# A change to a kernel

A Trainium2 kernel in raw Bass. Each change is traced through the code before it is run; then its result is given, and at the end why.

## The inputs

From the reference program:

~~~python
D_MODEL = 2048
BATCH = 1
SEQ = 256
DEPTH = 1
RMS_EPS = 1e-6
ATTN_HEADS = 16
ATTN_HEAD_DIM = 128
Q_LORA = 512
KV_LORA = 256
IDX_HEADS = 16
IDX_DIM = 64
INDEX_TOPK = 256
Q_BLOCK = 128
SSM_EXPAND = 2
SSM_INNER = SSM_EXPAND * D_MODEL
SSM_HEAD_DIM = 64
SSM_HEADS = SSM_INNER // SSM_HEAD_DIM
SSM_GROUPS = 8
SSM_HEADS_PER_GROUP = SSM_HEADS // SSM_GROUPS
SSM_STATE = 128
SSM_CONV = 4
SSM_CONV_DIM = SSM_INNER + 2 * SSM_GROUPS * SSM_STATE
SSM_CHUNK = 256
PEER_HEADS = 8
PEER_NKEYS = 128
PEER_EXPERTS = PEER_NKEYS * PEER_NKEYS
PEER_KEY_DIM = 128
PEER_TOPK = 16
PEER_BLOCK = 128
IN_WIDTHS = (Q_LORA, KV_LORA, IDX_DIM, IDX_HEADS, SSM_INNER, SSM_CONV_DIM, SSM_HEADS, D_MODEL, D_MODEL)
IN_WIDTH = sum(IN_WIDTHS)
IN_OFFSETS = tuple(int(o) for o in np.cumsum(IN_WIDTHS)[:-1])
kernel_name = "hybrid_dsa_mamba2_peer_block"
_drawn_inputs = setup_inputs
def setup_inputs(seed: int = 0) -> dict:
    key = jax.random.key(seed)
    ks = jax.random.split(key, 26)
    L = DEPTH
    f32 = jnp.float32
    def nrm(k, shape, fan_in):
        return jax.random.normal(k, shape, f32) * (fan_in ** -0.5)
    def gain(k, n):
        return 1.0 + 0.02 * jax.random.normal(k, (L, n), f32)
    dt0 = jnp.exp(jax.random.uniform(ks[13], (L, SSM_HEADS), f32, minval=float(np.log(1e-3)), maxval=float(np.log(1e-1))))
    return {
        "x": jax.random.normal(ks[0], (BATCH, SEQ, D_MODEL), f32),
        "g_norm1": gain(ks[1], D_MODEL),
        "w_in": nrm(ks[2], (L, D_MODEL, IN_WIDTH), D_MODEL),
        "g_cq": gain(ks[3], Q_LORA),
        "g_ckv": gain(ks[4], KV_LORA),
        "w_uq": nrm(ks[5], (L, Q_LORA, ATTN_HEADS * ATTN_HEAD_DIM), Q_LORA),
        "w_ukv": nrm(ks[6], (L, KV_LORA, ATTN_HEADS * 2 * ATTN_HEAD_DIM), KV_LORA),
        "g_qn": gain(ks[7], ATTN_HEAD_DIM),
        "g_kn": gain(ks[8], ATTN_HEAD_DIM),
        "w_iq": nrm(ks[9], (L, Q_LORA, IDX_HEADS * IDX_DIM), Q_LORA),
        "w_o_attn": nrm(ks[10], (L, ATTN_HEADS * ATTN_HEAD_DIM, D_MODEL), ATTN_HEADS * ATTN_HEAD_DIM),
        "conv_w": nrm(ks[11], (L, SSM_CONV, SSM_CONV_DIM), SSM_CONV),
        "conv_b": 0.02 * jax.random.normal(ks[12], (L, SSM_CONV_DIM), f32),
        "dt_bias": dt0 + jnp.log(-jnp.expm1(-dt0)),
        "a_log": jnp.log(jax.random.uniform(ks[14], (L, SSM_HEADS), f32, minval=1.0, maxval=16.0)),
        "d_skip": 1.0 + 0.1 * jax.random.normal(ks[15], (L, SSM_HEADS), f32),
        "g_ssm": gain(ks[16], SSM_INNER),
        "w_o_ssm": nrm(ks[17], (L, SSM_INNER, D_MODEL), SSM_INNER),
        "w_out": nrm(ks[18], (L, D_MODEL, D_MODEL), D_MODEL),
        "g_norm2": gain(ks[19], D_MODEL),
        "w_peer_q": nrm(ks[20], (L, D_MODEL, PEER_HEADS * 2 * PEER_KEY_DIM), D_MODEL),
        "peer_keys": nrm(ks[21], (L, PEER_HEADS, 2, PEER_NKEYS, PEER_KEY_DIM), PEER_KEY_DIM),
        "peer_u": nrm(ks[22], (L, PEER_EXPERTS, D_MODEL), D_MODEL),
        "peer_v": nrm(ks[23], (L, PEER_EXPERTS, D_MODEL), PEER_HEADS),
    }
def setup_inputs(seed=0):
    import zlib
    import numpy as np
    out = dict(_drawn_inputs(seed))
    spreads = {}
    factors = {'g_cq': 3.142,
     'g_ckv': 5.605,
     'g_qn': 6.281,
     'g_kn': 7.519,
     'g_ssm': 16.726,
     'conv_b': 3.958,
     'g_norm2': 7.468}
    for name, (base, spread) in spreads.items():
        noise = np.random.default_rng([zlib.crc32(name.encode()), seed]).standard_normal(out[name].shape)
        drawn = base * np.exp(spread * noise) if base else spread * noise
        out[name] = __import__('jax').numpy.asarray(drawn.astype(out[name].dtype))
    for name, factor in factors.items():
        out[name] = (out[name] * factor).astype(out[name].dtype)
    return out
~~~

## The kernel

This version passes the check below. Parts that the changes do not touch are left out, as marked.

~~~python
from contextlib import ExitStack
import concourse.bass as bass
from concourse import mybir
ALU = mybir.AluOpType
ACT = mybir.ActivationFunctionType
AX = mybir.AxisListType
F32 = mybir.dt.float32
F32R = mybir.dt.float32r
I32 = mybir.dt.int32
U32 = mybir.dt.uint32
P = 128
BANK = 512
PIECE_KC = 2
RING = 4
AHEAD = RING - 1
U_RING = 4
V_RING = 8
GROUP = 32
NEG = -1.0e30
FAR = 3.0e38
TAKEN = -3.4e38
EPS = 1e-6
RSQRT_MAGIC = float(0x5F3759DF)
class Steps:
    def __init__(self, eng, sem):
        self.eng, self.sem, self.n, self.offset = eng, sem, 0, 0
    def mark(self, instruction):
        instruction.then_inc(self.sem, 1)
        self.n += 1
        return self.n
    def wait(self, n=None):
        self.eng.wait_ge(self.sem, self.offset + (self.n if n is None else n))
    def wait_apart(self, passed):
        self.wait()
        self.eng.sem_inc(passed, 1)
    def enter(self, index, per_trip, first=0):
        self.n -= first * per_trip
        self.start, self.per = self.n, per_trip
        self.offset, self.first = index * per_trip, first
    def leave(self, trips):
        assert self.n - self.start == self.per, (self.n - self.start, self.per)
        self.n, self.offset = self.start + self.per * (trips + self.first), 0
def hybrid_block(nc, x, g_norm1, w_in, g_cq, g_ckv, w_uq, w_ukv, g_qn, g_kn, w_iq, w_o_attn,
                 conv_w, conv_b, dt_bias, a_log, d_skip, g_ssm, w_o_ssm, w_out,
                 g_norm2, w_peer_q, peer_keys, peer_u, peer_v, out):
    T, D = x.shape[1], x.shape[2]
    NT = T // P
    KC = D // P
    QL, KVL = g_cq.shape[1], g_ckv.shape[1]
    HD = g_qn.shape[1]
    HEADS = w_uq.shape[2] // HD
    IDXH = 16
    IDXD = w_iq.shape[2] // IDXH
    TOPK = T // 4
    SH = dt_bias.shape[1]
    INNER = g_ssm.shape[1]
    SG = 8
    GH = SH // SG
    SHD = INNER // SH
    CONVD = conv_w.shape[2]
    CC = CONVD // P
    XC = INNER // P
    TAPS = conv_w.shape[1]
    PH = peer_keys.shape[1]
    NK = peer_keys.shape[3]
    PK = 16
# ... lines 67 to 76 left out
    KP = KC // PIECE_KC
# ... lines 78 to 81 left out
    J = 4
    J_P = 2 + 2 + KP
    n_ya = n_attn + (J - 1) * J_P + 4
    n_ssm = n_ya + 4 * KP
    YA_EARLY = 2 * (J - 1)
    YA_ORDER = [(b, k) for ks in (range(YA_EARLY), range(YA_EARLY, KP)) for b in range(2) for k in ks]
    YA_ORDER += [(b, k) for b in (2, 3) for k in range(KP)]
    G_P = 4 * KP
# ... lines 90 to 94 left out
    def width_of(at):
        return BANK if at.per or at.k >= n_idx else (QL, IN2)[(at.k - n_first) // KP]
    top = [(nc.sbuf_base + 63) // 64 * 64]
    most = [0]
    def sb(name, shape, dtype=F32):
        size = 4
        for s in shape[1:]:
            size *= s
        t = nc.alloc_sbuf_tensor_at(name, shape, dtype, offset=top[0])
        top[0] += (size + 31) // 32 * 32
        most[0] = max(most[0], top[0])
        return t
# ... lines 107 to 115 left out
    COLS = 5 * CC + KC + XC + (QL + KVL) // P + 2 + KC
# ... lines 117 to 201 left out
    cum_dram = nc.dram_tensor("cum_dram", (SG, GH * T), F32, kind="Internal").ap()
    UNITS = NT * PH
# ... lines 204 to 207 left out
    top[0] = r_keys
    h2 = sb("h2", [P, NT, D])
    keys_t = sb("keys_t", [P, 2 * PH, NK])
    r_late = top[0]
    top[0] = r_bc
    gain2 = sb("gain2", [P, D])
    sq2 = sb("sq2", [P, NT, BANK])
    top[0] -= 4 * NT * BANK
    qp = sb("qp", [P, 2, 4, T])
    top[0] = r_after_bc
    q_act_hi = sb("q_act_hi", [P, KC, T], F32R)
    q_act_lo = sb("q_act_lo", [P, KC, T], F32R)
    sc_first = sb("sc_first", [P, 2 * PH, NK])
    top_v = sb("top_v", [P, 2, 2, PK])
    top_i = sb("top_i", [P, 2, 2, PK], U32)
    top_f = sb("top_f", [P, 2, 2, PK])
    pair_i = sb("pair_i", [P, 2, PK], U32)
    pair_hl = sb("pair_hl", [P, 2, 2, PK], U32)
    pair_f = sb("pair_f", [P, 2, 2, PK])
    block_ident = sb("block_ident", [P, GROUP])
    part = sb("part", [P, 2, 2, PK])
    pair_v = sb("pair_v", [P, 8, PK])
    g_max = sb("g_max", [P, UNITS])
    g_sum = sb("g_sum", [P, UNITS])
    g_inv = sb("g_inv", [P, UNITS])
    eid = sb("eid", [P, UNITS, PK], U32)
    gate = sb("gate", [P, UNITS, PK])
    dots = sb("dots", [P, 2, PK])
    gelu_s = sb("gelu_s", [P, 2, PK // 4, 4])
    share_s = sb("share_s", [P, 2, PK // 4, 4])
    gm_s = sb("gm_s", [P, 2, PK // 4, 4])
    assert top[0] <= r_after_y
    top[0] = r_late
    sc = [sc_first, sb("sc_last", [P, 2 * PH, NK])]
    v_eid = sb("v_eid", [P, UNITS, PK // 4, 4], U32)
    weight = sb("weight", [P, 2, PK // 4, 4, GROUP])
    top[0] = r_ident_end
    cand = sb("cand", [P, 2, PK, PK])
    pick = sb("pick", [P, 2, PK, PK])
    assert top[0] <= r_consts
    top[0] = r_act
    u_slots = sb("u_slots", [P, U_RING, D])
    r_v = top[0]
    v_slots = sb("v_slots", [P, V_RING, D])
    assert r_v == r_act + 2 * KC * T * 4 and 2 * D * 4 == RING * PIECE_KC * BANK * 4
    assert U_RING * D * 4 <= 2 * KC * T * 4
    assert top[0] <= r_after_bc and most[0] <= nc.sbuf_usable_end, most[0]
    with ExitStack() as ctx:
        def sem(name):
            return ctx.enter_context(nc.semaphore(name))
        acc = [ctx.enter_context(nc.psum_tensor(f"acc{i}", [P, 2, BANK], F32)) for i in "AB"]
        A, B = acc
        small = ctx.enter_context(nc.psum_tensor("small", [P, 2, BANK], F32))
        pair_d = ctx.enter_context(nc.psum_tensor("pair_d", [P, 2, BANK], F32))
        raw_landed = [sem(f"raw_landed{i}") for i in range(RING)]
        hi_split = sem("hi_split")
        lo_split = sem("lo_split")
        w_used = sem("w_used")
        acc_free_act = sem("acc_free_act")
        acc_free_dve = sem("acc_free_dve")
        small_full = sem("small_full")
        small_free_act = sem("small_free_act")
        small_free_dve = sem("small_free_dve")
        turned_hi = sem("turned_hi")
        rows_landed = sem("rows_landed")
        x_landed = [sem(f"x_landed{t}") for t in range(NT)]
        steps_landed = sem("steps_landed")
        consts = sem("consts")
        pool_step = sem("pool_step")
        dve_step = sem("dve_step")
        dve_passed = sem("dve_passed")
        pool_passed = sem("pool_passed")
        x_squared = sem("x_squared")
        x_rstd = sem("x_rstd")
# ... lines 282 to 327 left out
        v_landed = [sem(f"v_landed{i}") for i in range(V_RING)]
# ... lines 329 to 335 left out
        merged = sem("merged")
        summed = sem("summed")
        stored = sem("stored")
        U_turn_x = 1
        S0_dve = 1 + 8
        U_first = 9
        U_idx = U_first + 4
        U_cum = U_idx + IDXH
        U_attn = U_cum + 1
        J_AD = 3
        J_U, J_ACT, J_DVE = 12, 4, 8
        sf_act_j, sf_dve_j = IDXH, U_first + 4 + 1
        U_ssm = U_attn + J * J_U
        G_U, G_ACT, G_DVE = 4, 2, 2
        sf_act_g, sf_dve_g = sf_act_j + J * J_ACT, sf_dve_j + J * J_DVE
        U_late = U_ssm + SG * G_U
        sf_act_l, sf_dve_l = sf_act_g + SG * G_ACT, sf_dve_g + SG * G_DVE
        T_j = 8 + 3
        T_g = T_j + J * 2
        T_l = T_g + SG * 2
        af_dve_j, af_act_j = 4, 2
        af_dve_y, af_act_y = af_dve_j + J * J_AD - 1, af_act_j + 3 * J
        af_dve_g, af_act_g = af_dve_y, af_act_y + 4
        af_dve_l, af_act_l = af_dve_g + 5 * SG, af_act_g + 2 * SG
        N_CONSTS = 3
        CQ_AT = (4, 5)
        BC0_AT = (4, 9, 14)
        POOL_SPLITS = KP + 3
        FIRST_TOP = KP
        TOP_TICKS = 6
        X1_AT = (4, 5)
        SCORES_AT = 0
        LEAD = PK + 3
        def top_units(u):
            return range(2 * u, 2 * u + 2) if u < 8 else range(0)
        V_IN_U = PK * (UNITS - 1)
        FIRST_V_AT = (PK - 3, PK - 1)
        V_PAIRS = V_IN_U - 4
        def v_ring(n):
            return n if n < V_IN_U else n - U_RING
        def v_groups(n):
            return n // 4 + 1 if n < V_PAIRS else V_PAIRS // 4 + (n - V_PAIRS) // 2 + 1
        def v_freed(r):
            return v_groups(r if r < V_IN_U else r + U_RING)
        def v_slot(n):
            if V_IN_U <= n < V_IN_U + U_RING:
                return u_slots[:, n - V_IN_U, :]
            return v_slots[:, v_ring(n) % V_RING, :]
        def v_landing(n):
            if V_IN_U <= n < V_IN_U + U_RING:
                return u_landed[n - V_IN_U], (PK * UNITS // U_RING + 1) * 16
            return v_landed[v_ring(n) % V_RING], (v_ring(n) // V_RING + 1) * 16
        def gate_loads(trips, k):
            gates = range(2 * KP, 3 * KP)
            return (trips * sum(m % RING == k % RING for m in gates)
                    + sum(m % RING == k % RING and m <= k for m in gates))
        class At:
            def __init__(self, k, index=0, per=0):
                self.k, self.index, self.per = k, index, per
            def plus(self, n):
                return At(self.k + n, self.index, self.per)
            def count(self, add=0):
                return self.index * self.per + (self.k + add) if self.per else self.k + add
            def landed(self):
                loads, per = self.k // RING + 1, self.per // RING
                loads += min(max(self.k // RING + 1 - KP // RING, 0), KP // RING)
                if self.per == G_P:
                    trip, k = divmod(self.k - n_ssm, G_P)
                    loads += gate_loads(trip, k)
                    per += gate_loads(1, 0)
                elif self.k >= n_wout:
                    loads += gate_loads(SG, 0)
                return self.index * (per * 16) + loads * 16 if self.per else loads * 16
        sq_flat = sq[:, :, :].rearrange("p a b -> p (a b)")
        def chan(ps, c):
            return ps[:, c // 2, c % 2 * T:(c % 2 + 1) * T]
        def done(eng, at):
            eng.wait_ge(w_used, at.count(1))
        block = ctx.enter_context(nc.Block())
        @block.sync
        def _(sp):
            for t in range(NT):
                sp.dma_start(x_sb[:, t, :], x[0, t * P:(t + 1) * P, :]).then_inc(x_landed[t], 16)
            def piece(n, local, w, row0, col0, width=BANK):
                slot = local % RING
                if not (isinstance(n, int) and n < RING):
                    sp.wait_ge(lo_split, n - RING + 1)
                src = w[0, bass.ds(row0, PIECE_KC * P), bass.ds(col0, width)]
                sp.dma_start(w_raw[:, slot, :, 0:width],
                             src.rearrange("(k p) n -> p k n", p=P)).then_inc(raw_landed[slot], 16)
            def full_block(n, local, w, col0, width=BANK):
                for j in range(KP):
                    piece(n + j, local + j, w, j * PIECE_KC * P, col0, width)
            def gate_block(n, local, g):
                for j in range(KP):
                    slot = (local + j) % RING
                    sp.wait_ge(lo_split, n + j - RING + 1)
                    half = BANK // 2
                    for b in range(2):
                        src = w_in[0, j * PIECE_KC * P:(j + 1) * PIECE_KC * P,
                                   bass.ds(g * half + (c_gate + b * D), half)]
                        sp.dma_start(w_raw[:, slot, :, b * half:(b + 1) * half],
                                     src.rearrange("(k p) n -> p k n", p=P)).then_inc(raw_landed[slot], 16)
# ... lines 439 to 450 left out
            full_block(n_bc0, 0, w_in, c_bc)
            def trip(j, last=False):
                n = j * J_P + n_attn
                for k in range(2):
                    piece(n + k, k, w_uq, k * PIECE_KC * P, j * BANK)
                for k in range(2):
                    piece(n + 2 + k, 2 + k, w_ukv, 0, j * (2 * BANK) + k * BANK)
                if not last:
                    full_block(n + 4, 4, w_in, j * BANK + (c_bc + BANK))
# ... lines 460 to 484 left out
        def _(pool):
            steps = Steps(pool, pool_step)
            def select(t, pattern, base, channel, fill):
                steps.wait()
                return pool.affine_select(out=t, in_=t, pattern=pattern, compare_op=ALU.is_ge, fill=fill,
                                          base=base, channel_multiplier=channel)
# ... lines 491 to 496 left out
            steps.mark(pool.iota(iota_i[:, :], pattern=[[1, PK]], base=0, channel_multiplier=0))
            steps.wait()
            steps.mark(pool.affine_select(out=ident[:, :], in_=ident[:, :], compare_op=ALU.not_equal, fill=1.0,
                                          base=0, pattern=[[-1, P]], channel_multiplier=1))
# ... lines 501 to 507 left out
            steps.mark(pool.tensor_copy(iota16[:, :], iota_i[:, :]))
            steps.wait()
            for i, t in enumerate((tri, ones, ones)):
                pool.tensor_copy(cum_rhs0[:, i, :], t[:, :]).then_inc(consts, 1)
# ... lines 512 to 520 left out
            with pool.Fori(0, J - 1) as j:
                pool.wait_ge(acc_free_dve, j * J_AD + af_dve_j)
                pool.tensor_copy(conv_g[:, :, :], taps[:, :, bass.ds(j * 4 + (XC + 4), 4)]).then_inc(conv_g_ready, 1)
            pool.wait_ge(steps_landed, 48)
            pool.wait_ge(da_lo, 1)
            pool.wait_ge(small_free_dve, sf_dve_j)
            steps.mark(pool.tensor_copy(per_head[:, 4, :], steps_bc[:, 2, :]))
            steps.wait()
            pool.wait_ge(conv_act, 4)
            pool.wait_ge(acc_free_act, af_act_g)
# ... lines 531 to 533 left out
            with pool.Fori(0, SG) as g:
                pool.wait_ge(small_free_dve, g * G_DVE + sf_dve_g)
                pool.dma_start(cum_row[:, :, :].rearrange("p h t -> p (h t)"),
                               cum_dram[bass.ds(g, 1), :].broadcast_to([P, GH * T])).then_inc(cum_landed, 16)
                pool.tensor_copy(conv_g[:, :, :], taps[:, :, bass.ds(g * 4, 4)]).then_inc(group_ready, 1)
                pool.tensor_copy(bc_g[:, :, :], bc_pairs[:, :, bass.ds(g, 1), :].rearrange("p k g t -> p k (g t)")).then_inc(group_ready, 1)
                pool.tensor_copy(per_head_g[:, :, :], per_head[:, :, bass.ds(g * GH, GH)]).then_inc(group_ready, 1)
                pool.tensor_copy(gain_g[:, :], columns[:, bass.ds(g * 4 + (5 * CC + KC), 4)]).then_inc(group_ready, 1)
                pool.wait_ge(group_ready, g * 4 + 4)
                pool.wait_ge(small_free_act, g * G_ACT + (sf_act_g + G_ACT))
                for t in range(NT):
                    pool.tensor_tensor(y_skip[:, t, :].rearrange("p (h c) -> p h c", c=SHD),
                                       x_tok[:, t, :].rearrange("p (h c) -> p h c", c=SHD),
                                       per_head_g[:, 4, :].unsqueeze(2).broadcast_to([P, GH, SHD]),
                                       ALU.mult).then_inc(skip_ready, 1)
                pool.wait_ge(acc_free_act, g * 2 + (af_act_g + 2))
                ya_cols = ya[:, :, bass.ds(g * (BANK // 2), BANK // 2)]
                pool.tensor_tensor(ya_cols, ya_cols, gate_a[:, :, :], ALU.mult).then_inc(gated_a, 1)
            pool.wait_ge(gated_a, SG)
            for d in range(4):
                cols = slice(d * BANK, (d + 1) * BANK)
                pool.wait_ge(acc_free_dve, af_dve_l - 4 + d + 1)
                steps.mark(pool.tensor_tensor(yb[:, :, cols], yb[:, :, cols], gate_b[:, :, cols], ALU.mult))
                steps.wait()
                pool.tensor_tensor(ya[:, :, cols], ya[:, :, cols], yb[:, :, cols], ALU.add).then_inc(mixed, 1)
            pool.wait_ge(small_free_dve, sf_dve_l)
            pool.wait_ge(acc_free_dve, af_dve_l)
            for t in range(NT):
                pool.dma_start(x1[:, t, :], x[0, t * P:(t + 1) * P, :]).then_inc(late_landed[0], 16)
            pool.dma_start(keys[:, :, :], peer_keys[0].rearrange("h c k d -> k (h c) d")).then_inc(late_landed[1], 16)
            pool.dma_start(gain2[:, :], g_norm2[0:1, :].broadcast_to([P, D])).then_inc(late_landed[2], 16)
            def gather_u(u, k):
                n = PK * u + k
                if n >= U_RING:
                    pool.wait_ge(u_free, n - U_RING + 1)
                    pool.sem_inc(pool_passed, 1)
                pool.indirect_dma_start(u_slots[:, n % U_RING, :], None, peer_u[0],
                                        bass.IndirectOffsetOnAxis(ap=eid[:, u, k:k + 1], axis=0)
                                        ).then_inc(u_landed[n % U_RING], 16)
            def gather_v(n):
                u, m = n // PK, n % PK
                if n < 2:
                    pool.wait_ge(lo_split, n_all - 2 * (1 - n))
                elif n < 6:
                    pool.wait_ge(w_used, n_all - 2 * (1 - n % 2))
                elif n < V_RING:
                    pool.wait_ge(h2_ready, NT)
                    pool.wait_ge(small_full, U_late + 20 + 4 * NT)
                if V_IN_U <= n < V_IN_U + U_RING:
                    pool.wait_ge(u_free, PK * UNITS - U_RING + n - V_IN_U + 1)
                    pool.sem_inc(pool_passed, 1)
                elif n >= V_RING:
                    pool.wait_ge(v_free, v_freed(v_ring(n) - V_RING))
                    pool.sem_inc(pool_passed, 1)
                pool.indirect_dma_start(v_slot(n), None, peer_v[0],
                                        bass.IndirectOffsetOnAxis(ap=v_eid[:, u, m // 4, m % 4:m % 4 + 1], axis=0)
                                        ).then_inc(v_landing(n)[0], 16)
            pool.wait_ge(w_used, n_pq)
            def next_u(n):
                if n % PK == 0:
                    pool.wait_ge(unit_ids, n // PK + 1)
                gather_u(n // PK, n % PK)
            for n in range(PK):
                if n in FIRST_V_AT:
                    v = FIRST_V_AT.index(n)
                    if v == 0:
                        pool.wait_ge(v_ids, 1)
                    gather_v(v)
                next_u(n)
            sent = PK
            for n in range(len(FIRST_V_AT), PK * UNITS):
                ahead = 0 if n < 4 else n + PK - 3 if n < V_RING else n + min(LEAD + 1, PK - 3 + (n - V_RING) // 2)
                for k in range(sent, min(ahead, PK * UNITS)):
                    next_u(k)
                sent = max(sent, ahead)
                if n % PK == 0:
                    pool.wait_ge(v_ids, n // PK + 1)
                if not V_IN_U <= n < V_IN_U + U_RING:
                    gather_v(n)
                if V_IN_U - U_RING <= n < V_IN_U:
                    if n == V_IN_U - U_RING:
                        pool.wait_ge(v_ids, UNITS)
                    gather_v(n + U_RING)
        @block.scalar
        def _(act):
            def split(at):
                slot = at.k % RING
                act.wait_ge(raw_landed[slot], at.landed())
                if at.per or at.k >= RING:
                    act.wait_ge(w_used, at.count(1 - RING))
                w = width_of(at)
                act.activation(w_hi[:, slot, :, 0:w], w_raw[:, slot, :, 0:w], ACT.Copy).then_inc(hi_split, 1)
            def tick(at):
                if at.per or at.k + AHEAD < n_all:
                    split(at.plus(AHEAD))
            def full(u):
                act.wait_ge(small_full, u + 1)
            def turn_hi(u, bank, dst, gain, first):
                full(u)
                for i in range(2):
                    ins = act.activation(dst[:, first + i, :], small[:, bank, i * T:(i + 1) * T], ACT.Copy,
                                         scale=1.0 if gain is None else gain[:, first + i:first + i + 1])
                ins.then_inc(turned_hi, 1)
            def vec(i, row, v):
                n = v.shape[0]
                act.dma_start(rows[row:row + n, i, :], v).then_inc(rows_landed, 16)
            def by_rows(v):
                return v.rearrange("a (c p) -> (a c) p", p=P)
# ... lines 642 to 654 left out
            def x1_turn(r):
                if r % 2 == 0:
                    d = r // 2
                    act.wait_ge(acc_free_dve, af_dve_l + d + 1)
                    for t in range(NT):
                        act.activation(sq2[:, t, :], x1[:, t, d * BANK:(d + 1) * BANK], ACT.Square,
                                       accum_out=ss[:, 8 + 4 * t + d:9 + 4 * t + d]).then_inc(x1_squared, 1)
                turn_hi(U_late + 12 + r, r % 2, q_act_hi, g2, 2 * r)
# ... lines 663 to 713 left out
            def bias_bc(first, ready):
                act.wait_ge(conv_g_ready, ready)
                for c in range(4):
                    o = bc_t[:, c, :] if isinstance(first, int) else bc_t[:, bass.ds(first + c, 1), :].rearrange("p c t -> p (c t)")
                    act.activation(o, chan(pair_d, c), ACT.Identity, bias=conv_g[:, TAPS, c:c + 1],
                                   scale=conv_g[:, TAPS - 1, c:c + 1]).then_inc(conv_biased, 1)
# ... lines 720 to 725 left out
            q_gain, k_gain = columns[:, c_cqg + 6:c_cqg + 7], columns[:, c_cqg + 7:c_cqg + 8]
            def trip(j, last=False):
                def at(k):
                    return At(n_attn + (J - 1) * J_P + k) if last else At(n_attn + k, j, J_P)
                def use(k):
                    return j * J_U + (U_attn + k)
# ... lines 732 to 791 left out
                def at(k):
                    return At(n_ssm + k, g, G_P)
                def use(k):
                    return g * G_U + (U_ssm + k)
                def exps(first, n):
                    for i in range(first, first + n):
                        act.wait_ge(delayed, g * GH + (i + 1))
                        act.activation(mix_t[:, i, :], mix_t[:, i, :], ACT.Exp).then_inc(decayed, 1)
# ... lines 800 to 857 left out
            def unit_softmax(u):
                act.wait_ge(top_ready, u + 1)
                act.activation(gate[:, u, :], pair_v[:, u % 8, :], ACT.Exp, bias=g_max[:, u:u + 1],
                               accum_out=g_sum[:, u:u + 1]).then_inc(gate_exp, 1)
            def spread_ids(u):
                act.wait_ge(unit_ids, u + 1)
                for g in range(4):
                    for i in range(4):
                        ins = act.activation(v_eid[i * GROUP:(i + 1) * GROUP, u, :, g],
                                             eid[g * GROUP:(g + 1) * GROUP, u, 4 * i:4 * i + 4], ACT.Copy)
                ins.then_inc(v_ids, 1)
            def query_scores(b):
                for t in range(NT):
                    full(U_late + 20 + NT * b + t)
                    act.activation(sc[t][:, 4 * b:4 * b + 4, :].rearrange("p c k -> p (c k)"),
                                   small[:, t, :], ACT.Copy, scale=rstd[:, t:t + 1]).then_inc(small_free_act, 1)
# ... lines 874 to 892 left out
            def spread_blocks():
                for g in range(4):
                    for i in range(4):
                        yield slice(i * GROUP, (i + 1) * GROUP), slice(g * GROUP, (g + 1) * GROUP), g, slice(4 * i, 4 * i + 4)
            def spread_gates(u):
                act.wait_ge(scaled, u + 1)
                if u >= 2:
                    act.wait_ge(weighed, u - 1)
                for lanes, tokens, g, picks in spread_blocks():
                    act.activation(gm_s[lanes, u % 2, :, g], gate[tokens, u, picks], ACT.Copy)
            def unit_gelu(u):
                if u:
                    spread_gates(u)
                act.wait_ge(u_free, PK * (u + 1))
                for lanes, tokens, g, picks in spread_blocks():
                    ins = act.activation(gelu_s[lanes, u % 2, :, g], dots[tokens, u % 2, picks], ACT.Gelu)
                ins.then_inc(gelued, 1)
                if u == 0:
                    spread_ids(1)
                for v in top_units(u + 1):
                    unit_softmax(v)
                    spread_ids(v)
# ... lines 915 to 922 left out
        def _(dve):
            steps = Steps(dve, dve_step)
            def split(at):
                slot = at.k % RING
                dve.wait_ge(hi_split, at.count(1))
                w = width_of(at)
                dve.tensor_tensor(w_lo[:, slot, :, 0:w], w_raw[:, slot, :, 0:w], w_hi[:, slot, :, 0:w].bitcast(F32),
                                  ALU.subtract).then_inc(lo_split, 1)
            def tick(at):
                if at.per or at.k + AHEAD < n_all:
                    split(at.plus(AHEAD))
            def step(instruction):
                steps.mark(instruction)
                steps.wait()
            def rsqrt(n, width):
                v, y, a, i = rq_v[:, 0:n], rstd[:, 0:n], rq_a[:, 0:n], rq_i[:, 0:n]
                step(dve.tensor_scalar(v, ss[:, 0:n], 1.0 / width, EPS, ALU.mult, ALU.add))
                step(dve.tensor_scalar(i, v.bitcast(I32), 1, None, ALU.logical_shift_right))
                step(dve.tensor_scalar(y.bitcast(I32), i, -1.0, RSQRT_MAGIC, ALU.mult, ALU.add))
                for _ in range(3):
                    step(dve.scalar_tensor_tensor(a, y, -0.5, y, ALU.mult, ALU.mult))
                    step(dve.tensor_tensor(a, a, v, ALU.mult))
                    step(dve.scalar_tensor_tensor(y, a, 1.5, y, ALU.add, ALU.mult))
            RSQRT_STEPS = 3 + 3 * 3
            def conv_taps(acc_sb, ps, biased, first=None):
                dve.wait_ge(conv_biased, biased)
                for back in range(1, TAPS):
# ... lines 950 to 958 left out
                    if back < TAPS - 1:
                        steps.wait()
                ins.then_inc(acc_free_dve, 1)
            CONV_STEPS = 4 * (TAPS - 2)
            def turn_lo(count, bank, hi, lo, gain, first):
                dve.wait_ge(turned_hi, count)
                for i in range(2):
                    ins = dve.scalar_tensor_tensor(
                        lo[:, first + i, :], small[:, bank, i * T:(i + 1) * T],
                        1.0 if gain is None else gain[:, first + i:first + i + 1],
                        hi[:, first + i, :].bitcast(F32), ALU.mult, ALU.subtract)
                ins.then_inc(small_free_dve, 1)
# ... lines 971 to 986 left out
            for n in range(2 * KP + 1):
# ... lines 988 to 999 left out
                if n == 2 * KP - 1:
# ... lines 1001 to 1011 left out
                    for t in range(NT):
                        steps.mark(dve.tensor_tensor(sp[:, 0, t * SH:(t + 1) * SH], B[:, t, IN2 - SH:IN2], steps_bc[:, 0, :], ALU.add))
                    steps.wait()
                    dve.tensor_scalar(sp[:, 1, :], sp[:, 0, :], -1.0, None, ALU.mult).then_inc(acc_free_dve, 1)
                    dve.wait_ge(acc_free_dve, 3)
                    dve.tensor_tensor(sp[:, 1, :], sp[:, 1, :], sp[:, 0, :], ALU.min).then_inc(sp_in, 1)
            for b in range(2):
                dve.wait_ge(acc_free_act, b + 1)
# ... lines 1020 to 1086 left out
            for k in range(2):
                tick(At(n_attn + k))
            def trip(j, last=False):
                def at(k):
                    return At(n_attn + (J - 1) * J_P + k) if last else At(n_attn + k, j, J_P)
                def use(k):
                    return j * J_U + (U_attn + k)
                if not last:
                    steps.enter(j, RSQRT_STEPS + 1 + 4 * 2 + 4 + CONV_STEPS)
                dve.wait_ge(squared, j * 5 + (2 * NT + 1))
                dve.tensor_reduce(ss[:, 0:8], sq[:, :, :], AX.X, ALU.add).then_inc(sq_used, 1)
                tick(at(2))
                tick(at(3))
                dve.wait_ge(squared, j * 5 + (2 * NT + 5))
                dve.tensor_reduce(ss[:, 8:16], sq[:, :, :], AX.X, ALU.add).then_inc(sq_used, 1)
                dve.wait_ge(sq_used, j * 2 + 2)
                rsqrt(16, HD)
# ... lines 1104 to 1109 left out
                for k in range(4, 8):
                    tick(at(k))
                steps.wait()
                def copy_turned(h):
                    dve.wait_ge(small_full, use(8 + h) + 1)
                    dve.tensor_copy(prob_t[:, h % 2, :], small[:, h % 2, 0:3 * P]).then_inc(small_free_dve, 1)
                for pair in range(2):
                    for h in (2 * pair, 2 * pair + 1):
# ... lines 1118 to 1124 left out
                        for t, (a, b) in enumerate(((0, P), (P, 3 * P))):
                            steps.mark(dve.tensor_reduce(row_max[:, h, t:t + 1], prob[:, h, a:b], AX.X, ALU.max))
                        steps.wait()
                        dve.tensor_scalar(row_max[:, h, :], row_max[:, h, :], -1.0, None, ALU.mult).then_inc(masked, 1)
                    tick(at(8 + pair))
# ... lines 1130 to 1158 left out
            with dve.Fori(0, SG) as g:
                def at(k):
                    return At(n_ssm + k, g, G_P)
                steps.enter(g, CONV_STEPS + RSQRT_STEPS)
                def delays(first, n):
                    for i in range(first, first + n):
                        dve.scalar_tensor_tensor(mix_t[:, i, 0:2 * P], cum_row[:, i, :], per_head_g[:, 0, i:i + 1],
                                                 past[:, 0:2 * P], ALU.add, ALU.min)
                        dve.scalar_tensor_tensor(mix_t[:, i, 2 * P:3 * P], cum_row[:, i, P:2 * P],
                                                 per_head_g[:, 1, i:i + 1], past[:, 2 * P:3 * P],
                                                 ALU.add, ALU.min).then_inc(delayed, 1)
                for k in range(KP):
                    tick(at(k))
# ... lines 1172 to 1197 left out
                for t in range(NT):
                    dve.wait_ge(skip_ready, g * NT + (t + 1))
                    dve.tensor_tensor(y_skip[:, t, :], y_skip[:, t, :], pair_d[:, t, :], ALU.add).then_inc(y_taken, 1)
                for t in range(NT):
                    dve.wait_ge(y_taken, g * NT + (t + 1))
# ... lines 1203 to 1217 left out
                for d in range(4):
# ... lines 1219 to 1222 left out
                    dve.tensor_tensor(yb[:, :, d * BANK:(d + 1) * BANK], yb[:, :, d * BANK:(d + 1) * BANK],
                                      ps[:, :, :], ALU.add).then_inc(acc_free_dve, 1)
                    if d < 2:
                        tick(at(3 * KP + 2 * d + 3))
                steps.leave(SG)
            def x1_turn(r):
                turn_lo(T_l + 8 + r + 1, r % 2, q_act_hi, q_act_lo, columns[:, COLS - KC:COLS], 2 * r)
            for r in range(2):
                turn_lo(T_l + r + 1, r % 2, act_hi, act_lo, None, 2 * r)
            for n in range(4 * KP):
# ... lines 1233 to 1238 left out
                if k == KP - 1:
# ... lines 1240 to 1243 left out
                    dve.tensor_tensor(x1[:, :, cols], x1[:, :, cols], (A, B)[b % 2][:, :, :],
                                      ALU.add).then_inc(acc_free_dve, 1)
            def top_experts(units, between):
                t, h, n = units[0] // PH, units[0] % PH, len(units)
                now = slice(units[0] % 8, units[0] % 8 + n)
                all_units = slice(units[0], units[0] + n)
                def wait():
                    steps.wait_apart(dve_passed)
                def best16(k, vals, idxs, tables):
                    e = slice(8 * k, 8 * k + 8)
                    for v, tb in zip(vals, tables):
                        steps.mark(dve.max(v[:, e], tb))
                    wait()
                    for v, ix, tb in zip(vals, idxs, tables):
                        steps.mark(dve.max_index(ix[:, e], v[:, e], tb))
                        if k == 0:
                            steps.mark(dve.match_replace(tb, v[:, e], tb, TAKEN))
                keys_of = [(u, c) for u in range(n) for c in range(2)]
                dve.wait_ge(small_free_act, sf_act_l + 4 + NT * ((h + n - 1) // 2) + t + 1)
                for k in range(2):
                    best16(k, [top_v[:, u, c, :] for u, c in keys_of], [top_i[:, u, c, :] for u, c in keys_of],
                           [sc[t][:, 2 * (h + u) + c, :] for u, c in keys_of])
                    between()
                    wait()
                steps.mark(dve.tensor_copy(top_f[:, 0:n, :, :], top_i[:, 0:n, :, :]))
                steps.mark(dve.tensor_tensor(cand[:, 0:n, :, :],
                                             top_v[:, 0:n, 0, :].unsqueeze(3).broadcast_to([P, n, PK, PK]),
                                             top_v[:, 0:n, 1, :].unsqueeze(2).broadcast_to([P, n, PK, PK]), ALU.add))
                wait()
                for k in range(2):
                    best16(k, [pair_v[:, u % 8, :] for u in units], [pair_i[:, u, :] for u in range(n)],
                           [cand[:, u, :, :].rearrange("p i j -> p (i j)") for u in range(n)])
                    between()
                    wait()
                dve.tensor_scalar(g_max[:, all_units], pair_v[:, now, 0], -1.0, None, ALU.mult).then_inc(top_ready, n)
                steps.mark(dve.tensor_scalar(pair_hl[:, 0:n, 0, :], pair_i[:, 0:n, :], 4, None, ALU.logical_shift_right))
                steps.mark(dve.tensor_scalar(pair_hl[:, 0:n, 1, :], pair_i[:, 0:n, :], PK - 1, None, ALU.bitwise_and))
                wait()
                steps.mark(dve.tensor_copy(pair_f[:, 0:n, :, :], pair_hl[:, 0:n, :, :]))
                between()
                wait()
                for u in range(n):
                    steps.mark(dve.tensor_tensor((cand, pick)[u][:, :, :, :],
                                                 pair_f[:, u, :, :].unsqueeze(3).broadcast_to([P, 2, PK, PK]),
                                                 iota16[:, :].unsqueeze(1).unsqueeze(1).broadcast_to([P, 2, PK, PK]),
                                                 ALU.is_equal))
                wait()
                for u in range(n):
                    steps.mark(dve.tensor_tensor((cand, pick)[u][:, :, :, :], (cand, pick)[u][:, :, :, :],
                                                 top_f[:, u, :, :].unsqueeze(2).broadcast_to([P, 2, PK, PK]), ALU.mult))
                wait()
                for u in range(n):
                    for c in range(2):
                        steps.mark(dve.tensor_reduce(part[:, c, u, :], (cand, pick)[u][:, c, :, :], AX.X, ALU.add))
                between()
                wait()
                dve.scalar_tensor_tensor(eid[:, all_units, :], part[:, 0, 0:n, :], float(NK), part[:, 1, 0:n, :],
                                         ALU.mult, ALU.add).then_inc(unit_ids, n)
            def some_dots(u, first, n):
                for k in range(first, first + n):
                    i = PK * u + k
                    dve.wait_ge(u_landed[i % U_RING], (i // U_RING + 1) * 16)
                    slot = u_slots[:, i % U_RING, :]
                    dve.tensor_tensor_reduce(slot, slot, h2[:, u // PH, :], 1.0, 0.0, ALU.mult, ALU.add,
                                             dots[:, u % 2, k:k + 1]).then_inc(u_free, 1)
            def scale_gates(units):
                n = slice(units[0], units[-1] + 1)
                dve.wait_ge(gate_exp, units[-1] + 1)
                step(dve.reciprocal(g_inv[:, n], g_sum[:, n]))
                dve.tensor_tensor(gate[:, n, :], gate[:, n, :],
                                  g_inv[:, n].unsqueeze(2).broadcast_to([P, len(units), PK]),
                                  ALU.mult).then_inc(scaled, len(units))
            def weights_of(u):
                dve.wait_ge(gelued, u + 1)
                dve.tensor_tensor(share_s[:, u % 2, :, :], gelu_s[:, u % 2, :, :], gm_s[:, u % 2, :, :],
                                  ALU.mult).then_inc(shared, 1)
                if u >= 2:
                    dve.wait_ge(v_free, 4 * (u - 1))
                dve.wait_ge(shared, u + 1)
                dve.tensor_tensor(weight[:, u % 2, :, :, :].rearrange("p q g i -> p (q g) i"),
                                  block_ident[:, :].unsqueeze(1).broadcast_to([P, PK, GROUP]),
                                  share_s[:, u % 2, :, :].rearrange("p q g -> p (q g)").unsqueeze(2)
                                  .broadcast_to([P, PK, GROUP]), ALU.mult).then_inc(weighed, 1)
            def merge_first():
                dve.wait_ge(v_free, 4 * PH)
                for i, ps in enumerate((A, B)):
                    cols = x1[:, 0, i * 2 * BANK:(i + 1) * 2 * BANK]
                    dve.tensor_tensor(cols, cols, ps[:, :, :].rearrange("p b n -> p (b n)"),
                                      ALU.add).then_inc(merged, 1)
            def merge_last():
                for c in range(4):
                    dve.wait_ge(summed, c + 1)
                    cols = x1[:, 1, c * BANK:(c + 1) * BANK]
                    dve.tensor_tensor(cols, cols, (small, pair_d)[c // 2][:, c % 2, :], ALU.add).then_inc(merged, 1)
            def next_tick():
                if ticked[0] < 4 * KP:
                    tick(At(n_pq + ticked[0]))
                    ticked[0] += 1
# ... lines 1342 to 1363 left out
            def ticked_dot():
                some_dots(0, dotted[0], 1)
                dotted[0] += 1
                next_tick()
# ... lines 1368 to 1376 left out
            def dot():
                if dotted[0] < PK:
                    some_dots(0, dotted[0], 1)
                    dotted[0] += 1
# ... lines 1381 to 1391 left out
                def next_dots():
                    n = 1 if u == 1 else 2
                    some_dots(u, dotted[0], n)
                    dotted[0] += n
# ... lines 1396 to 1403 left out
        def _(pe):
            def piece(at, width, acc_out, hi, lo, kc, first, last, channels):
# ... lines 1406 to 1426 left out
                ins.then_inc(w_used, 1)
            def pieces(at, which, width, acc_out, channels=False):
                for k in which:
                    piece(at.plus(k), width, acc_out, act_hi, act_lo, PIECE_KC * k, k == 0, k == KP - 1, channels)
            def transpose_to(out, in_, n=P):
                return pe.transpose(out, in_, ident[0:n, 0:n])
            def turn(bank, src, first):
                for i in range(2):
                    for t in range(NT):
                        ins = transpose_to(small[:, bank, i * T + t * P:i * T + (t + 1) * P],
                                           src[:, t, (first + i) * P:(first + i + 1) * P])
                ins.then_inc(small_full, 1)
# ... lines 1439 to 1445 left out
            def turn_x(r):
                if r >= 1:
                    pe.wait_ge(small_free_dve, r)
                turn((U_turn_x + r) % 2, x_sb, 2 * r)
# ... lines 1450 to 1475 left out
            def bc0(k):
                pieces(At(n_bc0), range(k, k + 1), BANK, pair_d, True)
# ... lines 1478 to 1500 left out
            pe.matmul(cum[:, 1, :], cum_rhs0[:, 0, :], da_split[:, 1, :], start=False, stop=False)
            pe.matmul(cum[:, 1, :], cum_rhs0[:, 0, :], da_split[:, 3, :], start=False, stop=True).then_inc(small_full, 1)
            for k in range(len(BC0_AT) + 1, KP):
                bc0(k)
            def trip(j, last=False):
                def at(k):
                    return At(n_attn + (J - 1) * J_P + k) if last else At(n_attn + k, j, J_P)
                def act_free(n):
                    pe.wait_ge(small_free_act, j * J_ACT + (sf_act_j + n))
                def dve_free(n):
                    pe.wait_ge(small_free_dve, j * J_DVE + (sf_dve_j + n))
                def bc(first, n=1):
                    if not last:
                        pieces(at(4), range(first, first + n), BANK, pair_d, True)
                    else:
                        for i in range(first, first + n):
                            ya_piece(i)
                def turn_pair(src, k):
                    for i in range(2):
                        for t in range(NT):
                            ins = transpose_to(small[:, k % 2, i * T + t * P:i * T + (t + 1) * P],
                                               src[:, t, 2 * (k % 2) + i, 0:HD])
                    ins.then_inc(small_full, 1)
                def scores(h):
                    o = small[:, h % 2, :]
                    pe.matmul(o[:, 0:P], q_t[:, h, 0:P], k_t[:, h, 0:P], start=True, stop=True)
                    pe.matmul(o[:, P:3 * P], q_t[:, h, P:2 * P], k_t[:, h, :], start=True, stop=True).then_inc(small_full, 1)
                def turn_probs(h):
                    pe.wait_ge(probs, j * 4 + (h + 1))
                    dve_free(3 + h)
                    for b in range(3):
                        ins = transpose_to(small[:, h % 2, b * P:(b + 1) * P], prob[:, h, b * P:(b + 1) * P])
                    ins.then_inc(small_full, 1)
                def weigh(r):
                    for i in range(2):
                        h = 2 * r + i
                        o = A[:, r, i * T:(i + 1) * T]
                        pe.matmul(o, kv_raw[:, 0, h, HD:2 * HD], prob_t[:, i, 0:2 * P], start=True, stop=False)
                        ins = pe.matmul(o[:, P:2 * P], kv_raw[:, 1, h, HD:2 * HD], prob_t[:, i, 2 * P:3 * P],
                                        start=False, stop=True)
                    ins.then_inc(heads_full, 1)
# ... lines 1542 to 1580 left out
            def ya_piece(i):
                b, k = YA_ORDER[i]
                piece(At(n_ya + i), BANK, (pair_d, B, pair_d, A)[b], attn_hi, attn_lo, 2 * k, k == 0, k == KP - 1, False)
# ... lines 1584 to 1600 left out
                def at(k):
                    return At(n_ssm + k, g, G_P)
                def act_free(n):
                    pe.wait_ge(small_free_act, g * G_ACT + (sf_act_g + n))
# ... lines 1605 to 1645 left out
            def turn_merged(r):
                pe.wait_ge(mixed, r // 2 + 1)
                if r >= 2:
                    pe.wait_ge(small_free_dve, sf_dve_l + r - 1)
                turn(r % 2, ya, 2 * r)
            def turn_keys(r):
                if r >= 2:
                    pe.wait_ge(small_free_act, sf_act_l + r - 1)
                for c in range(4):
                    ins = transpose_to(small[:, r % 2, c * P:(c + 1) * P], keys[:, 4 * r + c, :])
                ins.then_inc(small_full, 1)
            def turn_x1(r):
                if r % 2 == 0:
                    pe.wait_ge(acc_free_dve, af_dve_l + r // 2 + 1)
                if r >= 2:
                    pe.wait_ge(small_free_dve, sf_dve_l + 8 + r - 1)
                turn(r % 2, x1, 2 * r)
            turn_merged(0)
            turn_merged(1)
            for n in range(4 * KP):
# ... lines 1666 to 1668 left out
                if k == 0:
                    pe.wait_ge(acc_free_dve, af_dve_l + max(b - 1, 0))
                pieces(At(n_wout + b * KP), range(k, k + 1), BANK, (A, B)[b % 2])
                if n + 2 < KP:
# ... lines 1673 to 1682 left out
            def key_scores(b):
                pe.wait_ge(acc_free_act, af_act_l + b + 1)
                for t in range(NT):
                    if b:
                        pe.wait_ge(small_free_act, sf_act_l + 4 + NT * (b - 1) + t + 1)
                    for c in range(4):
                        ins = pe.matmul(small[:, t, c * NK:(c + 1) * NK], qp[:, b % 2, c, t * P:(t + 1) * P],
                                        keys_t[:, 4 * b + c, :], start=True, stop=True)
                    ins.then_inc(small_full, 1)
# ... lines 1692 to 1709 left out
            for u in range(UNITS):
                t, h = u // PH, u % PH
                pe.wait_ge(weighed, u + 1)
                for q in range(4):
                    n = PK * u + 4 * q
                    together = 4 if n < V_PAIRS else 2
                    for first in range(0, 4, together):
                        group = range(first, first + together)
                        for g in group:
                            pe.wait_ge(*v_landing(n + g))
                        for c in range(4):
                            ps = ((A, B), (small, pair_d))[t][c // 2]
# ... lines 1722 to 1729 left out
_INS = ["x", "g_norm1", "w_in", "g_cq", "g_ckv", "w_uq", "w_ukv", "g_qn", "g_kn", "w_iq", "w_o_attn",
        "conv_w", "conv_b", "dt_bias", "a_log", "d_skip", "g_ssm", "w_o_ssm", "w_out",
        "g_norm2", "w_peer_q", "peer_keys", "peer_u", "peer_v"]
_OUTS = [((1, 256, 2048), "float32")]
def kernel(**inputs):
# ... lines 1735 to 1740 left out
    for name in _INS:
        a = _np.ascontiguousarray(inputs[name])
        arrays[f"in_{name}_dram"] = a
        args.append(nc.dram_tensor(f"in_{name}_dram", a.shape, _mybir.dt.from_np(a.dtype), kind="ExternalInput").ap())
    for i, (shape, dtype) in enumerate(_OUTS):
        dt = _mybir.dt.from_np(_np.dtype(dtype))
        args.append(nc.dram_tensor(f"out_{i}_dram", shape, dt, kind="ExternalOutput").ap())
# ... lines 1748 to 1752 left out
~~~

## The check

Each version is built for the chip and then run in the instruction-level simulator with its race detector on. The run must end, and the outputs must be finite and agree with the reference within bounds. A version can fail by a data race, a semaphore race, a deadlock, NaN or inf, wrong values, a read of memory that it has not written, or a refusal by the build. The simulator fills memory that was never written with NaN and refuses most reads of bytes that still belong to an earlier tile.

## Change 1, to the kernel above

~~~diff
--- before.py
+++ after.py
@@ -241,6 +241,7 @@
     sc = [sc_first, sb("sc_last", [P, 2 * PH, NK])]
     v_eid = sb("v_eid", [P, UNITS, PK // 4, 4], U32)
     weight = sb("weight", [P, 2, PK // 4, 4, GROUP])
+    half_eid = sb("half_eid", [P, 2, PK], U32)
     top[0] = r_ident_end
     cand = sb("cand", [P, 2, PK, PK])
     pick = sb("pick", [P, 2, PK, PK])
@@ -369,6 +370,9 @@
         def top_units(u):
             return range(2 * u, 2 * u + 2) if u < 8 else range(0)
         V_IN_U = PK * (UNITS - 1)
+        HALVED = PK * (UNITS - 2)
+        HALF_LAG = 4
+        EXPERTS = NK * NK
         FIRST_V_AT = (PK - 3, PK - 1)
         V_PAIRS = V_IN_U - 4
         def v_ring(n):
@@ -384,7 +388,9 @@
         def v_landing(n):
             if V_IN_U <= n < V_IN_U + U_RING:
                 return u_landed[n - V_IN_U], (PK * UNITS // U_RING + 1) * 16
-            return v_landed[v_ring(n) % V_RING], (v_ring(n) // V_RING + 1) * 16
+            r = v_ring(n)
+            halved = min(max(r // V_RING + 1 - HALVED // V_RING, 0), PK // V_RING)
+            return v_landed[r % V_RING], (r // V_RING + 1 + halved) * 16
         def gate_loads(trips, k):
             gates = range(2 * KP, 3 * KP)
             return (trips * sum(m % RING == k % RING for m in gates)
@@ -570,6 +576,25 @@
                 pool.indirect_dma_start(u_slots[:, n % U_RING, :], None, peer_u[0],
                                         bass.IndirectOffsetOnAxis(ap=eid[:, u, k:k + 1], axis=0)
                                         ).then_inc(u_landed[n % U_RING], 16)
+            def split_ids():
+                ids = v_eid[:, HALVED // PK, :, :].rearrange("p q g -> p (q g)")
+                for half, other in enumerate((ALU.is_ge, ALU.is_lt)):
+                    steps.mark(pool.tensor_scalar(half_eid[:, half, :], ids, float(EXPERTS // 2), float(1 << 20),
+                                                  other, ALU.mult))
+                steps.wait()
+                pool.sem_inc(pool_passed, 1)
+                for half in range(2):
+                    steps.mark(pool.tensor_tensor(half_eid[:, half, :], half_eid[:, half, :], ids, ALU.add))
+                steps.wait()
+                pool.sem_inc(pool_passed, 1)
+            def half_gather(n, half):
+                landed, value = v_landing(n)
+                if half:
+                    pool.wait_ge(landed, value - 16)
+                    pool.sem_inc(pool_passed, 1)
+                pool.indirect_dma_start(v_slot(n), None, peer_v[0],
+                                        bass.IndirectOffsetOnAxis(ap=half_eid[:, half, n % PK:n % PK + 1], axis=0),
+                                        bounds_check=EXPERTS - 1, oob_is_err=False).then_inc(landed, 16)
             def gather_v(n):
                 u, m = n // PK, n % PK
                 if n < 2:
@@ -585,6 +610,15 @@
                 elif n >= V_RING:
                     pool.wait_ge(v_free, v_freed(v_ring(n) - V_RING))
                     pool.sem_inc(pool_passed, 1)
+                if n == HALVED:
+                    split_ids()
+                if HALVED <= n < HALVED + PK:
+                    half_gather(n, 0)
+                    if n >= HALVED + HALF_LAG:
+                        half_gather(n - HALF_LAG, 1)
+                    return
+                if HALVED + PK <= n < HALVED + PK + HALF_LAG:
+                    half_gather(n - HALF_LAG, 1)
                 pool.indirect_dma_start(v_slot(n), None, peer_v[0],
                                         bass.IndirectOffsetOnAxis(ap=v_eid[:, u, m // 4, m % 4:m % 4 + 1], axis=0)
                                         ).then_inc(v_landing(n)[0], 16)
~~~

### Trace

1. Diff, in order.
 - `half_eid` [P, 2, 16] U32 is added after `weight`: 128 bytes per partition.
 - `HALVED`, `HALF_LAG`, `EXPERTS` are added.
 - `v_landing` adds `halved` to the count expected on `v_landed`.
 - `split_ids` computes two index tables on GpSimd with `pool_step` and `pool_passed`.
 - `half_gather` issues a bounds-checked gather into `v_slot(n)` and increments `v_landed`.
 - `gather_v` routes n in 224..239 to halves, with second halves issued four items later.

2. Constants. NT = 2 and PH = 8, so UNITS = 16 and PK * UNITS = 256. V_IN_U = 240, HALVED = 16 * 14 = 224, EXPERTS = 16384, V_PAIRS = 236. Unit 14 is the halved one.

3. Does every halved item get exactly two gathers? First halves run for n = 224..239. Inside that range `n >= HALVED + HALF_LAG` issues second halves of 224..235 at n = 228..239. The branch `HALVED + PK <= n < HALVED + PK + HALF_LAG` covers n = 240..243, giving second halves of 236..239. The loop skips n = 240..243 at its own index, but `gather_v(n + U_RING)` calls them at n = 236..239. All sixteen have both halves.

4. Is each second half issued after its first? The real order near the end is gather_v(236), (240), (237), (241), (238), (242), (239), (243), (244). gather_v(236) issues first 236 and second 232; gather_v(240) then issues second 236. gather_v(237) issues first 237 and second 233; gather_v(241) issues second 237. The real lag for these is one call rather than four, but the order holds.

5. Do the counts match? Slot 0 has r = 0, 8, ..., 216, which is 28 loads, or 448. Item 224 gives halved = min(29 - 28, 2) = 1, value (29 + 1) * 16 = 480. Its halves bring 464 and 480, and the second waits for 464. Item 232 gives (30 + 2) * 16 = 512, with halves at 496 and 512. Item 244 has r = 240: (31 + 2) * 16 = 528, one plain gather after 512. Below r = 224, r = 223 gives halved = 0. Slot 7 with 239 gives 512 likewise. The last item, 255, has r = 251 and slot 3: 528. The counts agree.

6. Could the wait for value - 16 be met by mixed increments? The Trainium skill's DMA page warns that two DMAs in flight on one semaphore can fill each other's count. Here `pool.wait_ge(landed, value - 16)` stands before the second issue, so only the first half can be in flight. The first half itself follows `v_free`, and that group was read only after the tensor engine's `pe.wait_ge(*v_landing(n + g))` on the earlier tenant. No two increments overlap. The same wait orders the two writes into the slot.

7. Which rows does each half write? `is_ge` 8192 gives 1 * 2^20 for high ids, then the add puts them above 16383, so half 0 keeps the low ids. `is_lt` makes half 1 keep the high ids. The two sets are complementary, so each partition is written by exactly one half, and the tensor engine waits for both. Values stay below 2^24, exact in fp32; the integer add has two U32 inputs and a U32 output, which the Trainium skill's GPSIMD page gives as exact. All operands are in SBUF. The Trainium skill does not say how `bounds_check` compares; `oob_is_err=False` with EXPERTS - 1 reads as skipping index values above 16383. Completion increments for skipped rows are likewise unstated.

8. Does the column match? `ids` flattens (q g), so column m is q = m // 4, g = m % 4. The plain path uses `m // 4, m % 4`, and `half_gather` uses `n % PK` = m. It matches.

9. Who writes the ids before `split_ids`? `spread_ids(14)` increments `v_ids` to 15; at n = 224 `pool.wait_ge(v_ids, n // PK + 1)` waits for 15 just before `gather_v(224)`. The two tensor_scalars are marked, then `steps.wait()` precedes the adds that read them, and another `steps.wait()` precedes the gathers. The in-place add has identical input and output patterns. `pool_step` gets four later increments; no `enter` is open on this `steps`, so its absolute count stays right.

10. Can the lag deadlock? gather_v(232) waits v_freed(224) = 57, which needs items 224..227; their second halves went out at 228..231. gather_v(236) waits v_freed(228) = 58, needing 228..231, sent at 232..235. gather_v(237..239) wait for 58 too. gather_v(244) waits v_freed(232) = 59, needing 232..235, whose second halves went out at 236..239. gather_v(248) waits v_freed(236) = 60, needing 236 and 237, sent within 240 and 241. Each is issued before its need.

11. Second 236 sits behind `u_free` >= 253. Does dot 252 need item 236? `weights_of(15)` waits `v_free` >= 56, meaning items below 224, and `weights_of(14)` waits 52. Gather 255 is sent before gather_v(236) with `u_free` >= 252, so dot 252 has its data on the way. Nothing there needs group 60. No cycle appears in the printed waits.

12. Reuse of the slot by the first half: item 224 waits v_freed(216) = 55, covering group 216..219, so slot 0 has been read. Item 232 takes slot 0 after 57, which includes both halves of 224. `half_eid` is written once and only read afterwards, so second halves four items late read unchanged indices.

13. Space. The block after `r_late` holds sc_last 8192, v_eid 1024, weight 4096, and now 128. `most` checks the usable end, but whether another live tensor starts just above `weight` depends on `r_keys` and the layout, which are left out. The total cannot be formed.

14. Forecast weighing: the riskiest new access is the second half's write into a slot the first half may still be writing, and it is closed by `pool.wait_ge(landed, value - 16)`. Counts, lag and indices all close. What remains is the unseen neighbour of `half_eid` and the bounds-check behaviour, neither of which shows a fault. A pass is expected.

Verdict before the run: it passes the check (chance of passing: 79 in 100).

### Result

The version passed the check. It also gave the right result on a Trainium2 chip.

## Why change 1 passed

A near version failed with a data race:

~~~text
RaceCondition: Single-core race (core 0)
WRITE(v_slots_159) without proper synchronization with prior op WRITE(v_slots_159) that updates v_landed0 to 464, but this WRITE only waited on v_landed0 >= 448. Both are SDMA packets (numbered per (queue, engine) ring, over the whole run, in the order their producers registered them): prior is packets on SWDGE queue 0 (qPoolDynamic) engines 0,1,2,3,4,5,6,7,8,9,10,11,12,13,14,15 (#480 on engine 0); current is packets on SWDGE queue 0 (qPoolDynamic) engines 0,1,2,3,4,5,6,7,8,9,10,11,12,13,14,15 (#481 on engine 0): same ring (engine 0), but no packet from #480 up to (not including) #481 carries  [cut]
[cut]
~~~

From that version to this one:

~~~diff
--- before.py
+++ after.py
@@ -372,4 +372,5 @@
         V_IN_U = PK * (UNITS - 1)
         HALVED = PK * (UNITS - 2)
+        HALF_LAG = 4
         EXPERTS = NK * NK
         FIRST_V_AT = (PK - 3, PK - 1)
@@ -587,4 +588,12 @@
                 steps.wait()
                 pool.sem_inc(pool_passed, 1)
+            def half_gather(n, half):
+                landed, value = v_landing(n)
+                if half:
+                    pool.wait_ge(landed, value - 16)
+                    pool.sem_inc(pool_passed, 1)
+                pool.indirect_dma_start(v_slot(n), None, peer_v[0],
+                                        bass.IndirectOffsetOnAxis(ap=half_eid[:, half, n % PK:n % PK + 1], axis=0),
+                                        bounds_check=EXPERTS - 1, oob_is_err=False).then_inc(landed, 16)
             def gather_v(n):
                 u, m = n // PK, n % PK
@@ -605,10 +614,10 @@
                     split_ids()
                 if HALVED <= n < HALVED + PK:
-                    for half in range(2):
-                        pool.indirect_dma_start(v_slot(n), None, peer_v[0],
-                                                bass.IndirectOffsetOnAxis(ap=half_eid[:, half, m:m + 1], axis=0),
-                                                bounds_check=EXPERTS - 1, oob_is_err=False,
-                                                ).then_inc(v_landing(n)[0], 16)
+                    half_gather(n, 0)
+                    if n >= HALVED + HALF_LAG:
+                        half_gather(n - HALF_LAG, 1)
                     return
+                if HALVED + PK <= n < HALVED + PK + HALF_LAG:
+                    half_gather(n - HALF_LAG, 1)
                 pool.indirect_dma_start(v_slot(n), None, peer_v[0],
                                         bass.IndirectOffsetOnAxis(ap=v_eid[:, u, m // 4, m % 4:m % 4 + 1], axis=0)
~~~

The easiest place to break is the second gather of an item in 224 to 239. Both halves target the same `v_slot(n)` from the Pool queue. The Trainium skill's DMA page states that two DMAs through one engine and queue are not ordered, and only the completion semaphore orders them. The line that supplies this is `pool.wait_ge(landed, value - 16)` under `if half:`.

Item 224 in slot 0 follows 28 loads, so `v_landed0` stands at 448. Its halves bring 464 and 480, `v_landing(224)` gives 480, and the second half waits for 464.

The near version issued both halves in `for half in range(2)` with no wait between them. Its message matches: the prior write updates `v_landed0` to 464, while the current one had waited only for 448. Only the first half of item 224 takes `v_landed0` from 448 to 464, so the pair is the two halves of item 224. The message also notes the same ring, which did not help.

The two index tables keep complementary ids, so the rows written are disjoint; the checker reported the slot writes all the same. Whether the near version harms a chip is not shown.

The delay behind `HALF_LAG` does not order the writes. It puts other gathers between the halves, and each second half still goes out before the group that needs it: for example the halves of 224 to 227 go out at 228 to 231, before 232 waits for 57.

The trace in hindsight. The forecast was right. Step 6 decided it, with the counts of step 5. Step 5 is false on the last item: "255, has r = 251 and slot 3: 528"; 251 // 8 + 1 is 32, plus 2 is 34, so 544. Step 12 is false in "`half_eid` is written once": each half is written by `tensor_scalar` and again by the in-place add, as step 9 says; nothing writes it after `split_ids`. Step 7 read `bounds_check` as skipping large ids and left open whether the increment still completes; the right result in simulator and on the chip supports the reading and indicates that it does complete. Step 13 rested on left-out layout lines; the pass shows the added 128 bytes did no harm in these runs.

To carry over. When one gather into a slot is split into two on the same semaphore, check that the second waits for the first one's full completion count, even where queue and ring are the same. Then check that later counts for that slot include the extra increment.
